# A change to a kernel

A Trainium2 kernel in Tile. Each change is traced through the code before it is run; then its result is given, and at the end why.

## The inputs

From the reference program:

~~~python
D_MODEL = 2048
BATCH = 1
SEQ = 256
DEPTH = 1
DEC_BATCH = 8
DEC_SEQ = 4
PAST_LEN = 2048
PAGE_SIZE = 128
D_MIX = D_MODEL
CONV_CH = D_MIX // 2
HGRN_WIDTH = D_MIX - CONV_CH
CONV_WIDTH = 31
HGRN_HEAD_K = 128
HGRN_HEAD_V = 128
HGRN_HEADS = HGRN_WIDTH // HGRN_HEAD_K
HGRN_CHUNK = 64
N_GROUPS = 4
EXPERTS_PER_GROUP = 8
N_EXPERTS = N_GROUPS * EXPERTS_PER_GROUP
TOP_K_IN_GROUP = 2
D_EXPERT = D_MODEL // 4
EPS = 1e-6
IN_COLS = 2 * CONV_CH + 2 * HGRN_HEADS * HGRN_HEAD_K + 2 * HGRN_HEADS * HGRN_HEAD_V
kernel_name = "hybrid_conformerconv_hgrn2_hmoe_step"
_drawn_inputs = setup_inputs
def setup_inputs(seed: int = 0) -> dict:
    key = jax.random.key(seed)
    ks = jax.random.split(key, 24)
    def nrm(k, shape, scale):
        return jax.random.normal(k, shape, jnp.float32) * scale
    return {
        'x_prompt': nrm(ks[0], (BATCH, SEQ, D_MODEL), 1.0),
        'x_sample': nrm(ks[1], (DEC_BATCH, DEC_SEQ, D_MODEL), 1.0),
        'state_conv': nrm(ks[2], (DEPTH, DEC_BATCH, CONV_WIDTH - 1, CONV_CH), 0.5),
        'state_hgrn': nrm(ks[3], (DEPTH, DEC_BATCH, HGRN_HEADS, HGRN_HEAD_K, HGRN_HEAD_V), 0.1),
        'norm_mix': 1.0 + nrm(ks[4], (DEPTH, D_MODEL), 0.02),
        'w_in': nrm(ks[5], (DEPTH, D_MODEL, IN_COLS), D_MODEL ** -0.5),
        'w_dw': nrm(ks[6], (DEPTH, CONV_WIDTH, CONV_CH), CONV_WIDTH ** -0.5),
        'b_dw': nrm(ks[7], (DEPTH, CONV_CH), 0.02),
        'ln_conv_g': 1.0 + nrm(ks[8], (DEPTH, CONV_CH), 0.02),
        'ln_conv_b': nrm(ks[9], (DEPTH, CONV_CH), 0.02),
        'lb_logits': nrm(ks[10], (DEPTH + 1, HGRN_HEADS * HGRN_HEAD_K), 0.5),
        'hgrn_norm_g': 1.0 + nrm(ks[11], (DEPTH, HGRN_HEAD_V), 0.02),
        'w_out': nrm(ks[12], (DEPTH, D_MIX, D_MODEL), D_MIX ** -0.5),
        'norm_ffn': 1.0 + nrm(ks[13], (DEPTH, D_MODEL), 0.02),
        'w_router_group': nrm(ks[14], (DEPTH, D_MODEL, N_GROUPS), D_MODEL ** -0.5),
        'b_router_group': nrm(ks[15], (DEPTH, N_GROUPS), 0.01),
        'w_router_expert': nrm(ks[16], (DEPTH, D_MODEL, N_EXPERTS), D_MODEL ** -0.5),
        'b_router_expert': nrm(ks[17], (DEPTH, N_EXPERTS), 0.01),
        'w_exp_gate': nrm(ks[18], (DEPTH, N_EXPERTS, D_MODEL, D_EXPERT), D_MODEL ** -0.5),
        'w_exp_up': nrm(ks[19], (DEPTH, N_EXPERTS, D_MODEL, D_EXPERT), D_MODEL ** -0.5),
        'w_exp_down': nrm(ks[20], (DEPTH, N_EXPERTS, D_EXPERT, D_MODEL), D_EXPERT ** -0.5),
        'norm_final': 1.0 + nrm(ks[21], (D_MODEL,), 0.02),
    }
def setup_inputs(seed=0):
    import zlib
    import numpy as np
    out = dict(_drawn_inputs(seed))
    spreads = {}
    factors = {'hgrn_norm_g': 13.645,
     'b_router_group': 200.0,
     'b_router_expert': 15.128,
     'norm_final': 20.909,
     'b_dw': 3.614,
     'ln_conv_g': 11.065,
     'ln_conv_b': 5.492,
     'norm_ffn': 4.046}
    for name, (base, spread) in spreads.items():
        noise = np.random.default_rng([zlib.crc32(name.encode()), seed]).standard_normal(out[name].shape)
        drawn = base * np.exp(spread * noise) if base else spread * noise
        out[name] = __import__('jax').numpy.asarray(drawn.astype(out[name].dtype))
    for name, factor in factors.items():
        out[name] = (out[name] * factor).astype(out[name].dtype)
    return out
~~~

## The kernel

This version passes the check below. Parts that the changes do not touch are left out, as marked.

~~~python
from contextlib import ExitStack, nullcontext
import numpy as np
import concourse.bass as bass
import concourse.tile as tile
from concourse import mybir
from concourse._compat import with_exitstack
F32 = mybir.dt.float32
F32R = mybir.dt.float32r
BF16 = mybir.dt.bfloat16
I32 = mybir.dt.int32
AF = mybir.ActivationFunctionType
ALU = mybir.AluOpType
AX = mybir.AxisListType
PSUM = bass.MemoryType.PSUM
D = 2048
KT = 16
NP = 256
NS = 32
N = NP + NS
TT = 96
NT = 3
CW = 31
NE = 32
# ... lines 24 to 42 left out
VB = 2
# ... lines 44 to 49 left out
KORD = list(range(8, 16)) + list(range(8))
EPS = 1e-6
LNEXP = "natural_log_exp_and_others"
def constants():
# ... lines 54 to 79 left out
    for i, d in enumerate((f, g)):
        o = 0
        for k, v in d.items():
# ... lines 83 to 87 left out
    m = [np.tile(x[:, (p // h) % 2 == 1], (1, 2)) for x, h in zip(m, (1, 2, 4, 8, 16))] + small
# ... lines 89 to 97 left out
def trunk_step(ctx: ExitStack, tc: tile.TileContext, a, o):
    nc = tc.nc
    V, S, G, T = nc.vector, nc.scalar, nc.gpsimd, nc.tensor
    const = ctx.enter_context(tc.tile_pool(name="const", bufs=1))
    S.preload_act_table_set(LNEXP)
    ident = const.tile([128, 128], F32, name="ident")
    S.dma_start(out=ident, in_=a["id"])
    def C(name):
        i, lo, hi = COFF[name]
        return (cr if i else cf)[:, lo:hi]
# ... lines 108 to 113 left out
    wr = const.tile([128, KT * 36 + 28], F32, name="wr")
# ... lines 115 to 118 left out
    e64 = const.tile([TT, NE], BF16, name="e64")
# ... lines 120 to 122 left out
    psz = ctx.enter_context(tc.tile_pool(name="psz", bufs=1, space=PSUM))
    ps_stack = [ExitStack()]
    ps_now = {}
    def banks(**tags):
# ... lines 127 to 129 left out
        ps_now.update(tags, pool=ps_stack[0].enter_context(tc.tile_pool(name="psb", bufs=1, space=PSUM)))
    def bank(tag):
        if tag == "z":
            return psz.tile([128, 512], F32, name=tag, tag=tag, bufs=2)
        return ps_now["pool"].tile([128, 512], F32, name=tag, tag=tag, bufs=ps_now[tag])
    banks(**PS0)
    NSLOT = {"raw": 3, "hi": 2, "lo": 2}
    slots = ctx.enter_context(tc.tile_pool(name="slots", bufs=1))
    def wslot(tag, dt=F32):
        if tag[0] == "x":
            return xsl.tile([128, 2048], F32, name=tag, tag=tag, bufs=XA if tag == "xa" else XB)
        return slots.tile([128, 2048], dt, name=tag, tag=tag, bufs=NSLOT[tag])
    def lnexp():
        return tc.issue_after(S.preload_act_table_set(LNEXP).ins)
    def rsqrt(dst, src, scale, t, n):
        m, y = t[:, 0], t[:, 1]
        V.tensor_scalar(m, src, scale, EPS, op0=ALU.mult, op1=ALU.add)
        S.activation(y, src, AF.Ln, scale=scale, bias=eps[:n])
        S.activation(y, y, AF.Exp, scale=-0.5)
        y2 = t[:, 2]
        V.tensor_mul(y2, y, y)
        V.scalar_tensor_tensor(m, y2, -0.5, m, op0=ALU.mult, op1=ALU.mult)
        V.scalar_tensor_tensor(dst, m, 1.5, y, op0=ALU.add, op1=ALU.mult)
    early, loads = [], []
    def load_cols(src, c):
        w = wslot("raw").rearrange("p (k c) -> p k c", c=128)
        loads.append(nc.sync.dma_start(out=w, in_=src[:, :, c * 128:(c + 1) * 128]).ins)
        return w
    def project(src, c, xh, xl, xf=None, tag="z"):
        w = early.pop(0) if early else load_cols(src, c)
        if xf is not None:
            ps = bank("z")
# ... lines 162 to 167 stand in the diff
            while x_end:
                order.enter_context(tc.issue_after(x_end.pop().ins))
# ... lines 170 to 184 stand in the diff
            if lane and lane[0][2]():
                try:
                    next(lane[0][1])
                except StopIteration:
                    lane.pop(0)
    def finish(upto=None):
        while any(upto in (None, name) for lane in lanes.values() for name, _, _ in lane):
            advance()
    cl = ctx.enter_context(tc.tile_pool(name="cl", bufs=1))
    def half(pool, name, tag, dt=F32):
        return pool.tile([128, 8, N], dt, name=name, tag=tag)
    def cols(*hs):
        return [h[:, k] for h in hs for k in range(8)]
# ... lines 198 to 200 left out
    c1 = s1.enter_context(tc.tile_pool(name="c1", bufs=1))
# ... lines 202 to 208 left out
    hp = s1.enter_context(tc.tile_pool(name="hp", bufs=1))
    hlo = cols(half(hp, "hla", "l0", F32R), half(hp, "hlb", "l1", F32R))
    hT = cols(half(hp, "ha", "c0"), half(hp, "hb", "c1"))
    xs = ExitStack()
    xp = xs.enter_context(tc.tile_pool(name="xp", bufs=1))
    xt = xp.tile([TT, NT, D], F32, name="xt")
    x0, x1 = a["x_prompt"][0], a["x_sample"].rearrange("b t d -> (b t) d")
    def load_x(h):
        cs = slice(h * 1024, (h + 1) * 1024)
        for t in range(2):
            nc.sync.dma_start(out=xt[:, t, cs], in_=x0[t * TT:(t + 1) * TT, cs])
        nc.sync.dma_start(out=xt[0:64, 2, cs], in_=x0[192:256, cs])
        nc.sync.dma_start(out=xt[64:96, 2, cs], in_=x1[:, cs])
# ... lines 222 to 231 left out
    early += [load_cols(w_in, c) for c in FIRST]
# ... lines 233 to 235 left out
    pb = bank("gsm")
    par_t = T.transpose(pb[:, :NPAR], prow, ident[:NPAR, :NPAR])
    V.tensor_copy(par, pb[:, :NPAR])
    nmix, bdw, lng, lnb, lbl, nffn, hng = (par[:, 0:16], par[:, 16:24], par[:, 24:32], par[:, 32:40],
# ... lines 240 to 245 left out
    def xpose(k, copy):
        pb = bank("tp")
        for t in range(NT):
            T.transpose(pb[:, t * TT:(t + 1) * TT], xt[:, t, k * 128:(k + 1) * 128], ident[:TT, :TT])
        copy(xT[k], pb[:, :N])
    for h in range(2):
        for t in range(NT):
            xv = xt[:, t, h * 1024:(h + 1) * 1024]
            if t < 2:
                S.activation(junk, xv, AF.Square, accum_out=ssq[:, t, h:h + 1])
            else:
                V.scalar_tensor_tensor(junk2, xv, 1.0, xv, op0=ALU.mult, op1=ALU.mult, accum_out=ssq[:, t, h:h + 1])
        if h == 0:
            for k in range(8):
                xpose(k, S.copy if k % 4 == 3 else V.tensor_copy)
    V.reduce_sum(rstd, ssq, axis=AX.X)
    rsqrt(rstd, rstd, 1.0 / D, rt, TT)
    pb = bank("tp")
    for t in range(NT):
        T.transpose(pb[:, t * TT:(t + 1) * TT], rstd[:, t:t + 1].to_broadcast([TT, 128]), ident[:TT, :TT])
    rb = xp.tile([128, N], F32, name="rb")
    V.tensor_copy(rb, pb[:, :N])
    with tc.issue_after(par_t.ins):
        for k in range(8, KT):
            xpose(k, S.copy)
    for k in range(KT):
        V.scalar_tensor_tensor(hT[k], xT[k], nmix[:, k:k + 1], rb, op0=ALU.mult, op1=ALU.mult)
        x_end = [S.copy(hhi[k], hT[k])]
# ... lines 274 to 279 stand in the diff
    S.copy(wdw.rearrange("p j w -> p (j w)"), pb[:, :8 * CW])
    lt = xp.tile([128, 4, 8], F32, name="lt")
    V.tensor_max(lt[:, 0], lbl[:, 0:8], lbl[:, 8:16])
    V.tensor_sub(lt[:, 1], lbl[:, 0:8], lt[:, 0])
    V.tensor_sub(lt[:, 2], lbl[:, 8:16], lt[:, 0])
    S.activation(lt[:, 1:3], lt[:, 1:3], AF.Exp)
    V.tensor_add(lt[:, 3], lt[:, 1], lt[:, 2])
    V.reciprocal(lt[:, 3], lt[:, 3])
    V.tensor_mul(lbc, lt[:, 1], lt[:, 3])
    V.tensor_scalar(oml, lbc, -1.0, 1.0, op0=ALU.mult, op1=ALU.add)
    V.tensor_scalar(nom, oml, -1.0, None, op0=ALU.mult)
# ... lines 291 to 293 left out
    wk = wk_stack.enter_context(tc.tile_pool(name="wk", bufs=1))
    def W(shape, name, bufs=2, dt=F32):
        return wk.tile(shape, dt, name=name, tag=name, bufs=bufs)
    xlg = const.tile([128, N], F32, name="xlg")
    def logits(ps, x, c):
        u = 64 * (c % 2)
        T.matmul(ps[u:u + 64, :N], wr[:, c * 36:c * 36 + 64], x, start=c < 2, stop=c >= KT - 2)
    def router_rows():
        V.memset(wr[:, KT * 36:], 0.0)
        wr3 = wr[:, :KT * 36].rearrange("p (k e) -> p k e", e=36)
        nc.sync.dma_start(out=wr3[:, :, 0:4], in_=a["w_router_group"][0].rearrange("(k p) e -> p k e", p=128))
# ... lines 305 to 311 stand in the diff
                    in_=a["state_conv"][0, :, 4:30].rearrange("b w c -> b (w c)"))
    def x_logits(_):
        router_rows()
        ps = bank("tp")
        for c in range(KT):
            logits(ps, xT[c], c)
        S.copy(xlg, ps[:, :N])
    stv = a["state_conv"][0].rearrange("(g b) w c -> (b w) g c", g=2)
    nz = [0]
    def zcol(c):
        nz[0] += 1
        return project(w_in, c, hhi, hlo, hT if nz[0] <= 2 else None)
    conv_in = {}
    npd = [0, None]
    def conv_z(j):
        stc = W([120, 2, 128], "stc")
        G.dma_start(out=stc, in_=stv[:, :, j * 128:(j + 1) * 128])
        ps = zcol(8 + j)
        sg = W([128, N], "sg")
        with tc.high_priority():
            S.activation(sg, ps, AF.Sigmoid)
        ps = zcol(j)
# ... lines 334 to 336 left out
        us = W([128, NS], "us")
        with tc.high_priority():
            V.tensor_mul(ep[:, 30:], ps[:, :NP], sg[:, :NP])
            V.tensor_mul(us, ps[:, NP:], sg[:, NP:])
        S.copy(es[:, :, 30:34], us.rearrange("p (b t) -> p b t", t=4))
        tp = bank("tp")
        for g in range(2):
            T.transpose(tp[:, g * 120:(g + 1) * 120], stc[:, g], ident[:120, :120])
        S.copy(es[:, :, 0:30], tp[:, :240].rearrange("p (b w) -> p b w", w=30))
        tp = bank("tp")
        T.transpose(tp[:30, 0:128], ep[:, NP:NP + 30], ident)
        T.matmul(tp[32:64, 0:128], us, ident, start=True, stop=True)
        uc = W([64, 128], "uc", 1)
        S.copy(uc[:30], tp[:30, 0:128])
        S.copy(uc[32:64], tp[32:64, 0:128])
# ... lines 352 to 354 left out
    def conv_taps(j):
        ep, es = conv_in.pop(j)
        if j == 0:
            catc.append(half(hp, "catc", "c0"))
        cr = catc[0][:, j]
        tot = None
        for w0 in range(0, CW - NSTT, 4):
            pd = cl.tile([128, 2, 4, NP], F32, name="pd", tag=f"t{npd[0] // 2 % 2}") if npd[0] % 2 == 0 else npd[1]
            npd[1] = pd
            pg = pd[:, npd[0] % 2]
            npd[0] += 1
            for i in range(4):
                w = w0 + i
                S.activation(pg[:, i], ep[:, w:w + NP], AF.Identity, scale=wdw[:, j, w:w + 1],
                             bias=bdw[:, j:j + 1] if w == 0 else 0.0)
            if tot is None:
# ... lines 371 to 376 left out
        for w in range(CW - NSTT, CW):
            V.scalar_tensor_tensor(cr[:, :NP], ep[:, w:w + NP], wdw[:, j, w:w + 1], cr[:, :NP],
                                   op0=ALU.mult, op1=ALU.add)
        for u in range(2):
            pr = W([128, 496], "pr", 1).rearrange("p (t b w) -> p t b w", t=2, b=8)
            for t in range(2):
                V.tensor_mul(pr[:, t], es[:, :, 2 * u + t:2 * u + t + CW],
                             wdw[:, j, None, :].to_broadcast([128, 8, CW]))
            V.reduce_sum(cr[:, NP:].rearrange("p (b t) -> p t b", t=4)[:, 2 * u:2 * u + 2], pr, axis=AX.X)
        V.tensor_scalar(cr[:, NP:], cr[:, NP:], bdw[:, j:j + 1], None, op0=ALU.add)
    catc, cath, parts_hl = [], [], []
    def split(src, j, hi, lo):
        S.copy(hi[:, j], src[:, j])
        V.tensor_sub(lo[:, j], src[:, j], hi[:, j].bitcast(F32))
    def mean(x):
        ps = bank("tp")
# ... lines 393 to 397 left out
        ps = bank("tp")
        T.matmul(ps[:, :N], C("s4").to_broadcast([128, 128]), m4, start=True, stop=True)
        return ps
    def norm_mean(_):
        craw = catc[0]
        pm = mean(lambda j: craw[:, j])
        for j in range(8):
            V.tensor_sub(craw[:, j], craw[:, j], pm[:, :N])
            sqs.append(W([128, N], "sqc", 4))
            ins = S.activation(sqs[j], craw[:, j], AF.Square)
        sqs.append(ins)
    def norm_var(_):
        sqi = sqs.pop()
# ... lines 411 to 419 left out
        S.activation(x, x, AF.Silu, scale=lng[:, j:j + 1], bias=lnb[:, j:j + 1])
# ... lines 421 to 427 left out
        ps = zcol(40 + j)
# ... lines 429 to 434 left out
    def gated(j):
        gt = grp.pop(("gt", j))
        rs = grp["rs", j // 4]
        hh = j % 4
# ... lines 439 to 458 left out
        ps = zcol(24 + j)
# ... lines 460 to 463 left out
        S.activation(fg, sg, AF.Identity, scale=oml[:, j:j + 1], bias=lbc[:, j:j + 1])
        k = W([128, N], "k")
        S.activation(k, sg, AF.Identity, scale=nom[:, j:j + 1], bias=oml[:, j:j + 1])
# ... lines 467 to 471 left out
        ps = zcol(16 + j)
# ... lines 473 to 479 left out
        ps = zcol(32 + j)
# ... lines 481 to 493 left out
    def attend(j):
        k, q, qf, v, fg, td = parts.pop(j)
        hh = j % 4
# ... lines 497 to 502 left out
        att = W([128, 3, 128], "att")
# ... lines 504 to 511 left out
        def grow(k, qf, h):
            m = N if h < 4 else NP
            n = m // (2 * h)
            k2, q2 = W([128, N], "kv", VB), W([128, N], "qv", VB)
# ... lines 516 to 533 left out
        k1, qf1 = grow(k, qf, 1)
# ... lines 535 to 539 left out
        k2, qf2 = grow(k1, qf1, 2)
# ... lines 541 to 580 left out
        tp = bank("tp").rearrange("p (a b) -> p a b", b=128)
# ... lines 582 to 611 left out
    def sample(gi):
# ... lines 613 to 615 left out
        att = W([128, 32], "atts", 1)
# ... lines 617 to 640 left out
    def pair_state(p, up=None):
        gps, qes = grp["ps"], grp["q"]
        hs = (2 * p, 2 * p + 1)
# ... lines 644 to 650 left out
        for b in range(8):
            for h in hs:
                hh = h % 4
# ... lines 654 to 657 left out
        for h in hs:
            V.tensor_mul(s0[h], s0[h], dec[:, h, :, None].to_broadcast([128, 8, 128]))
            for u in range(2):
                pn = bank("att")
# ... lines 662 to 672 left out
    def sample_out(gi, tok, att4):
# ... lines 674 to 679 left out
        S.copy(cath[0][:, gi * 4:gi * 4 + 4, NP:], po[:, 0:128].rearrange("p (h t) -> p h t", t=32))
        sq = W([128, 128], "sqs", 1)
        sqi = S.activation(sq, po[:, 0:128], AF.Square)
        T.matmul(gps[:, 488:489], sq, on128[:, 0:1], start=True, stop=True)
        grp["ms", gi] = gps
        grp["msi", gi] = sqi
    late = []
    def later(f, urge=False):
        def run(j):
            with tc.high_priority() if urge else nullcontext():
# ... lines 690 to 696 left out
    for step in ("h0 H0 c0 h1 H1 x t0 c1 h2 H2 t1 c2 h3 H3 t2 c3 s0 R0 h4 H4 t3 c4 h5 H5 p2 t4 c5 c6 h6 H6 t5 c7 t6 h7 H7 t7 R1 g0 a0 g1 a1 m v g2 a2 g3 a3 f0 f1 f2 f3 f4 f5 f6 f7 g4 g5 a4 a5 g6 g7 a6 a7").split():
        kind, j = step[0], int(step[1:] or 0)
        if kind in beside:
            lane = "a" if kind == "a" else "m" if kind in "mvf" else "H"
            ready = (lambda j=j: ("rs", j // 4) in grp) if kind == "a" else lambda: True
            lanes[lane].append((step, beside[kind](j), ready))
# ... lines 703 to 711 left out
    sm = ctx.enter_context(tc.tile_pool(name="sm", bufs=1))
    acc = sm.tile([TT, NT, D], F32, name="acc")
    xsl = ctx.enter_context(tc.tile_pool(name="xs", bufs=1))
    p2 = ExitStack()
    w2 = p2.enter_context(tc.tile_pool(name="w2", bufs=1))
    chi, clo = cols(chc, parts_hl[0]), cols(clc, parts_hl[1])
    for t in range(2):
        nc.sync.dma_start(out=acc[:, t], in_=x0[t * TT:(t + 1) * TT])
    nc.sync.dma_start(out=acc[0:64, 2], in_=x0[192:256])
    nc.sync.dma_start(out=acc[64:96, 2], in_=x1)
    ssq2 = sm.tile([TT, NT, KT], F32, name="ssq2")
    w_out = a["w_out"][0].rearrange("(k p) c -> p k c", p=128)
    prl = bank("o")
# ... lines 725 to 736 left out
    npm = sm.tile([128, KT], F32, name="npm")
    nc.sync.dma_start(out=npm.rearrange("p (q i) -> p q i", i=4),
                      in_=a["norm_ffn"].rearrange("l (q p i) -> p (l q) i", p=128, i=4))
    def wlast(es, q, cuts):
        ws = [xslot().rearrange("p (k c) -> p k c", c=512) for _ in es]
        for i in range(cuts):
            ks = slice(i * 4 // cuts, (i + 1) * 4 // cuts)
            for w, e in zip(ws, es):
                src = wlv[bass.ds(e, 1), q, :, ks].rearrange("e p k c -> (e p) k c")
                nc.sync.dma_start(out=w[:, ks], in_=src)
# ... lines 747 to 751 left out
            return ahead.pop((which, who(e), q))
        view = (wgv, wuv, wdv[:, q // 2])[which]
        i = q % 2 if which == 2 else q
        w = xslot(over).rearrange("p (k c) -> p k c", c=1024 if which == 2 else 512)
        src = view[e, i] if isinstance(e, int) else view[bass.ds(e, 1), i].rearrange("e p k c -> (e p) k c")
        queue.dma_start(out=w, in_=src)
        return w
    ltok, ldec = late
# ... lines 760 to 766 stand in the diff
                              in_=a["state_hgrn"][0, :, 4 + hh].rearrange("b d v -> d b v"))
    def late_scale():
        for hh in range(4):
            V.tensor_mul(ls0[hh // 2][:, hh % 2], ls0[hh // 2][:, hh % 2],
# ... lines 771 to 798 stand in the diff
            which, q, e = i // 2 % 2, i // 4, i % 2
        else:
            n = len(es)
# ... lines 802 to 812 stand in the diff
        tp = bank("tp").rearrange("p (a b) -> p a b", b=128)
# ... lines 814 to 831 stand in the diff
        if c == LATE + 5:
            with tc.issue_after(vi.ins):
                late_scale()
# ... lines 835 to 845 stand in the diff
        return w2.tile(shape, dt, name=name)
    def b3(x, n):
        return x[:, :, None].to_broadcast([TT, NT, n])
    rs2 = sv([TT, NT], "rs2")
    rt2 = sv([TT, 3, NT], "rt2")
    V.reduce_sum(rs2, ssq2, axis=AX.X)
    with ahead_ln:
        rsqrt(rs2, rs2, 1.0 / D, rt2, TT)
    lg = sv([TT, NT, 36], "lg")
    V.tensor_add(xlg, xlg, prl[:, :N])
    tp = bank("tp")
    for t in range(NT):
        sel = T.matmul(tp[:TT, t * 36:(t + 1) * 36], xlg[:, t * TT:(t + 1) * TT], C("sel"), start=True, stop=True)
    for t in range(NT):
        V.scalar_tensor_tensor(lg[:, t], tp[:TT, t * 36:(t + 1) * 36], rs2[:, t:t + 1], rbias,
                               op0=ALU.mult, op1=ALU.add)
# ... lines 862 to 873 stand in the diff
    V.reduce_max(gm, gl, axis=AX.X)
    ohg = sv([TT, NT, 4], "ohg")
    V.tensor_tensor(ohg, gl, b3(gm, 4), op=ALU.is_equal)
    V.scalar_tensor_tensor(ohg, ohg, -1000.0, iot[:, None, :4].to_broadcast([TT, NT, 4]), op0=ALU.mult, op1=ALU.add)
    gf = tv([TT, NT], "gf")
    V.tensor_reduce(gf, ohg, axis=AX.X, op=ALU.min)
    V.tensor_tensor(ohg, ohg, b3(gf, 4), op=ALU.is_equal)
# ... lines 881 to 883 left out
    el = sv([TT, NT, 8], "el")
    V.reduce_sum(el, eg, axis=AX.X)
# ... lines 886 to 890 left out
    V.scalar_tensor_tensor(bf1, df1, 0.0, C("tri8")[:TT, None, :].to_broadcast([TT, NT, 64]),
                           op0=ALU.is_equal, op1=ALU.mult)
    V.scalar_tensor_tensor(bf1, df1, 0.0, bf1, op0=ALU.is_gt, op1=ALU.add)
    od = sv([TT, NT, 8], "od")
    V.reduce_sum(od, bf, axis=AX.X)
    def b4(x):
        return x.to_broadcast([TT, NT, 4, 8])
    pk = sv([TT, 3, NT, 8], "pk")
    V.tensor_scalar(pk[:, 2], od, 1.5, None, op0=ALU.is_lt)
    mb = tv([TT, NT, NE], "mb", BF16)
    V.tensor_mul(mb.rearrange("p t (g e) -> p t g e", e=8), b4(pk[:, 2, :, None, :]), b4(ohg[:, :, :, None]))
    nm = tv([TT, NT, 2], "nm")
    V.tensor_scalar(nm, mb[:, :, 0:2], -float(EXB), float(EXB), op0=ALU.mult, op1=ALU.add)
    pr, pn = bank("o"), bank("tp")
    for t in range(NT):
        T.matmul(pr[:TT, t * NE:(t + 1) * NE], onb, e64, start=True, stop=False)
        for u in range(t):
            T.matmul(pr[:TT, t * NE:(t + 1) * NE], onb, mb[:, u], start=False, stop=False)
# ... lines 909 to 914 stand in the diff
    key = sv([TT, 2, NT], "key")
    rows = sv([128, 4, N], "rows")
    xei = sv([1, 2 * XPAIRS + 1], "xei", I32)
    eid = sv([1, NE - NST], "eid", I32)
    def weights():
        ge = sv([TT, NT, 4], "ge")
        V.tensor_sub(ge, gl, b3(gm, 4))
        S.activation(ge, ge, AF.Exp)
        v1, v2 = sv([TT, NT], "v1"), sv([TT, NT], "v2")
        V.reduce_max(v1, el, axis=AX.X)
        V.tensor_mul(od, pk[:, 1], el)
        V.reduce_sum(v2, od, axis=AX.X)
        pt = sv([TT, NT], "pt")
        V.reduce_sum(pt, ge, axis=AX.X)
        V.reciprocal(pt, pt)
        wts = sv([TT, 2, NT], "wts")
        dd = sv([TT, NT], "dd")
# ... lines 932 to 938 left out
    def slot_rows(wts):
        for i, src in enumerate((key[:, 0], key[:, 1], wts[:, 0], wts[:, 1])):
            pb = bank("z")
            for t in range(NT):
                in_turn(T.transpose, pb[:, t * TT:(t + 1) * TT], src[:, t:t + 1].to_broadcast([TT, 128]), ident[:TT, :TT])
            nc.any.tensor_copy(rows[:, i], pb[:, :N])
    p2.close()
    ek = ctx.enter_context(tc.tile_pool(name="ek", bufs=1))
    def X(shape, name, bufs=2, dt=F32):
        return ek.tile(shape, dt, name=name, tag=name, bufs=bufs)
    last_mm = [None]
    def in_turn(f, *args, **kw):
        with tc.issue_after(last_mm[0]) if last_mm[0] is not None else nullcontext():
            i = f(*args, **kw)
        last_mm[0] = i.ins
        return i
    def mm(*args, **kw):
        return in_turn(T.matmul, *args, **kw)
    def keys():
# ... lines 958 to 973 stand in the diff
        rk = e3[:, 0:m]
        nj = e3[:, m:2 * m]
        V.scalar_tensor_tensor(nj, cnt[:, NST:], float(NE), iot[:, :m], op0=ALU.mult, op1=ALU.subtract)
        gt = e2[:, 96:96 + m * m].rearrange("p (e f) -> p e f", f=m)
        V.tensor_tensor(gt, nj[:, None, :].to_broadcast([TT, m, m]), nj[:, :, None].to_broadcast([TT, m, m]),
                        op=ALU.is_gt)
        V.reduce_sum(rk, gt, axis=AX.X)
        V.tensor_copy(cap, C("cap")[:TT])
        V.tensor_copy(base, C("base")[:TT])
        t1 = e3[:, 2 * m:3 * m]
        V.tensor_scalar(t1, rk, 2 * NDP - 0.5, -0.5 * CAP, op0=ALU.is_ge, op1=ALU.mult)
        V.tensor_add(cap[:, NST:], cap[:, NST:], t1)
        V.tensor_scalar(t1, rk, 0.5 * CAP, NDP * float(CAP), op0=ALU.mult, op1=ALU.min)
        V.scalar_tensor_tensor(t1, rk, 0.5 * CAP, t1, op0=ALU.mult, op1=ALU.add)
        V.tensor_scalar(base[:, NST:], t1, float(NST * CAP), None, op0=ALU.add)
        nx4 = e2[:, 96 + m * m:96 + m * m + 4 * NE].rearrange("p (e i) -> p e i", i=4)
        V.scalar_tensor_tensor(far, cnt, float(CAP), cap, op0=ALU.add, op1=ALU.subtract)
        V.tensor_tensor(nx4, far[:, :, None].to_broadcast([TT, NE, 4]),
                        C("thr")[:TT, None, :].to_broadcast([TT, NE, 4]), op=ALU.is_gt)
        V.reduce_sum(far, nx4, axis=AX.X)
        xs1 = e3[:, 4 * m:4 * m + NE + 1]
        V.memset(xs1[:, 0:1], 0.0)
        V.tensor_tensor_scan(xs1[:, 1:], C("ones")[:TT], far, 0.0, op0=ALU.mult, op1=ALU.add)
        V.tensor_add(lim, C("base")[:TT], cap)
        V.tensor_sub(shift, base, C("base")[:TT])
        V.scalar_tensor_tensor(far, xs1[:, :NE], float(CAP), lim, op0=ALU.mult, op1=ALU.subtract)
        V.scalar_tensor_tensor(far, far, float(EXB), shift, op0=ALU.add, op1=ALU.subtract)
        k3 = e3[:, 100:100 + 18].rearrange("p (a i t) -> p a i t", a=3, i=2)
        for n, v in enumerate((lim, shift, far)):
            V.tensor_mul(pd.rearrange("p i t e -> p (i t) e"), oh.rearrange("p i t e -> p (i t) e"),
                         v[:, None, :].to_broadcast([TT, 2 * NT, NE]))
            V.reduce_sum(k3[:, n], pd, axis=AX.X)
        V.tensor_tensor(k3[:, 0], key, k3[:, 0], op=ALU.is_ge)
        V.tensor_mul(k3[:, 0], k3[:, 0], k3[:, 2])
        V.tensor_add(key, key, k3[:, 1])
        V.tensor_add(key, key, k3[:, 0])
        return rk, xs1, gt
    def ids(rk, xs1, gt):
        m = NE - NST
        g = gt[0:1]
        V.tensor_tensor(g, rk[0:1, None, :].to_broadcast([1, m, m]),
                        C("iota")[0:1, 0:m, None].to_broadcast([1, m, m]), op=ALU.is_equal)
        V.tensor_mul(g, g, C("iota")[0:1, None, NST:NE].to_broadcast([1, m, m]))
# ... lines 1017 to 1020 left out
        xid = ek.tile([1, n, NE], F32, name="xid", tag="hid", bufs=1)
        V.tensor_tensor(xid, xs1[0:1, None, 1:].to_broadcast([1, n, NE]),
                        C("iota")[0:1, 0:n, None].to_broadcast([1, n, NE]), op=ALU.is_le)
        V.reduce_sum(xe[:, m:m + n], xid, axis=AX.X)
        V.tensor_scalar(xe[:, m:m + n], xe[:, m:m + n], float(NE - 1), None, op0=ALU.min)
        V.tensor_copy(xe[:, m + n:m + n + 1], xs1[0:1, NE:NE + 1])
        V.tensor_copy(xei, xe[:, m:m + n + 1])
    class Block:
# ... lines 1029 to 1032 left out
        def rows(self, u):
            return slice(self.w * u, self.w * (u + 1))
# ... lines 1035 to 1046 left out
        def gather(self, q):
            if q == 0:
                self.xg = cl.tile([128, KT, 128], F32, name="xg", tag="t3")
            pb = bank("tp").rearrange("p (a b) -> p a b", b=128)
            for i in range(4):
                k = 4 * q + i
                for t in range(NT):
                    mm(pb[:, i], h2[t][:, k * 128:(k + 1) * 128], self.P[:, t], start=t == 0, stop=t == NT - 1)
            return V.tensor_mul(self.xg[:, 4 * q:4 * q + 4], pb, npm[:, 4 * q:4 * q + 4, None].to_broadcast([128, 4, 128]))
        def gu(self, vi, q):
# ... lines 1057 to 1059 left out
            for i in range(4):
                k = 4 * q + i
                for u, w in enumerate(ws):
                    mi = mm(self.pg[vi][self.rows(u)], self.xg[:, k, self.rows(u)], w[:, i],
                            start=k == 0, stop=k == KT - 1)
            return mi
        def slots(self):
            sc = X([128, 1], "sc")
            V.tensor_scalar(sc, C("pcol"), float(self.base), None, op0=ALU.add)
            pj = X([128, N], "pj", 1)
            self.wc = wc = X([128, 3], "wc")
            for i in range(2):
                V.scalar_tensor_tensor(pj, rows[:, i], sc, rows[:, 2 + i], op0=ALU.is_equal, op1=ALU.mult,
                                       accum_out=wc[:, i:i + 1])
# ... lines 1074 to 1082 left out
        def turn(self):
            pb = bank("tp").rearrange("p (a b) -> p a b", b=128)
            for f in range(4):
                in_turn(T.transpose, pb[:, f], self.hid[:, f * 128:(f + 1) * 128], ident)
            self.hd = X([128, 4, 128], "hd", 1)
            S.copy(self.hd, pb)
        def down(self, h, g):
            if g == 0:
                self.py = [bank("o") for _ in range(2)]
            ws = [wload(2, e, 2 * h + g, self.over) for e in self.e]
            for k in range(2):
                f = 2 * g + k
                for c in range(2):
                    for u, w in enumerate(ws):
                        mm(self.py[c][self.rows(u)], self.hd[:, f, self.rows(u)],
                           w[:, k, c * 512:(c + 1) * 512], start=f == 0, stop=f == 3)
        def out(self, c, py):
            yh, yl = X([128, 512], "yh", 2, F32R), X([128, 512], "yl", 2, F32R)
            S.activation(yh, py, AF.Copy, scale=self.wc[:, 2:3])
            V.scalar_tensor_tensor(yl, py, self.wc[:, 2:3], yh.bitcast(F32), op0=ALU.mult, op1=ALU.subtract)
            self.y[c] = (yh, yl)
        def combine(self, c, tags):
            ps = [bank(tags[t]) for t in range(NT)]
            for t in range(NT):
                for i, y in enumerate(self.y[c]):
                    mm(ps[t][:TT], self.PT[:, t * TT:(t + 1) * TT], y, start=i == 0, stop=i == 1)
            for t in range(NT):
                av = acc[:, t, c * 512:(c + 1) * 512]
                V.tensor_add(av, av, ps[t][:TT])
    CT = ("z", "z", "tp")
# ... lines 1113 to 1121 left out
        py = p.py
        p.combine(1, CT)
        return py
    def pair_alone(p):
        p.onehot()
        p.gather(0)
        for vi in range(2):
            for q in range(4):
                p.gu(vi, q)
                if vi == 0 and q < 3:
# ... lines 1132 to 1135 left out
        py = pair_down(p)
        for c in (2, 3):
            p.out(c, py[c - 2])
            p.combine(c, CT)
    def in_a_row(ps, first=False, last=False):
        prev, py = None, None
        for n, p in enumerate(ps):
            end = last and n == len(ps) - 1
            nxt = ps[n + 1] if n + 1 < len(ps) else None
            if n == 0:
# ... lines 1146 to 1154 stand in the diff
            for i, (vi, q) in enumerate(steps):
                p.gu(vi, q)
# ... lines 1157 to 1163 stand in the diff
                            ids(*k)
                if prev is not None and i < 2:
                    prev.out(2 + i, py[i])
                    prev.combine(2 + i, CT)
                if i == 3:
                    if nxt is not None:
                        nxt.onehot()
                    if end:
                        final_weights()
                    if first and n == 0:
# ... lines 1174 to 1179 left out
            if nxt is not None:
# ... lines 1181 to 1183 left out
            if nxt is not None:
                nxt.gather(2)
            py = pair_down(p, (lambda: nxt.gather(3)) if nxt is not None else lambda: None)
# ... lines 1187 to 1190 left out
    def last_down(p, si):
        with tc.issue_after(si.ins):
            fin["pre"] = lnexp()
        p.turn()
        for c in range(4):
            ws = wlast(p.e, c, CUTS if c >= CUT0 else 1)
            py = bank("o")
            for f in range(4):
                for u, w in enumerate(ws):
# ... lines 1200 to 1202 left out
            for t in range(NT):
                pz = fin["pz"][t] if c == 3 else bank("att" if (3 * c + t) % 2 else "z")
                for i, y in enumerate((yh, yl)):
                    mm(pz[:TT], p.PT[:, t * TT:(t + 1) * TT], y, start=i == 0 and c < 3, stop=i == 1)
                if c < 3:
                    av = acc[:, t, c * 512:(c + 1) * 512]
                    V.tensor_add(av, av, pz[:TT])
            final_chunk(c)
            if c == 2:
                fin["pz"] = [bank(tag) for tag in ("att", "z", "att")]
                for t in range(NT):
                    mm(fin["pz"][t][:TT], ident[:TT, :TT], acc[:, t, 3 * 512:], start=True, stop=False)
    fin = {}
    def final_weights():
        row = cl.tile([1, D], F32, name="nfr", tag="t0")
        G.dma_start(out=row, in_=a["norm_final"][None, :])
        one = X([1, TT], "one", 1)
        V.memset(one, 1.0)
        fin["nf"] = cl.tile([TT, D], F32, name="nf", tag="t1")
        for c in range(4):
            pz = bank("z")
            T.matmul(pz[:TT], one, row[:, c * 512:(c + 1) * 512], start=True, stop=True)
            S.copy(fin["nf"][:, c * 512:(c + 1) * 512], pz[:TT])
        fin["jk"] = cl.tile([TT, 4, 512], F32, name="jk", tag="t2")
        fin["fs"] = X([TT, NT, 4], "fs", 1)
    def final_chunk(c):
        cs = slice(c * 512, (c + 1) * 512)
        nf, jk, fs = fin["nf"], fin["jk"], fin["fs"]
        for t in range(NT):
            av = acc[:, t, cs] if c < 3 else fin["pz"][t][:TT]
            S.activation(jk[:, t], av, AF.Square, accum_out=fs[:, t, c:c + 1])
            if c < 3:
                V.tensor_mul(av, av, nf[:, cs])
# ... lines 1236 to 1238 left out
        V.reduce_sum(rf, fs, axis=AX.X)
# ... lines 1240 to 1297 left out
    last_mm[0] = None
# ... lines 1299 to 1327 left out
~~~

## The check

Each version is built for the chip and then run in the instruction-level simulator with its race detector on. The run must end, and the outputs must be finite and agree with the reference within bounds. A version can fail by a data race, a semaphore race, a deadlock, NaN or inf, wrong values, a read of memory that it has not written, or a refusal by the build. The simulator fills memory that was never written with NaN and refuses most reads of bytes that still belong to an earlier tile. Tile gives a tile its slot at its first write; tiles of one tag take their slots in the order in which the code first writes them, while other ready work may be reordered; a deadlock over slots is found when the kernel is built. The race detector takes semaphore waits and drains, with what follows from them, as order. Queue order serves between TensorE's matmuls and transposes, except in the row-tile case below; on another engine it does not order a compute instruction's write after an earlier compute instruction's read, whatever the distance. It also counts as data races, when nothing orders them, two engines on one PSUM bank and 32-partition quadrant, reads included; two matmuls from different row tiles of one tiling mode into one bank and quadrant; and two Pool instructions in which different Q7 cores both read or both write the same 16 partitions, the cores being counted from each operand's start partition. A wait on an engine's compute instruction covers its earlier compute instructions. Most reads of SBUF or PSUM bytes last written under another tensor's name are refused, padding included.

## Change 1, to the kernel above

~~~diff
--- before.py
+++ after.py
@@ -162,6 +162,11 @@
             for k in range(KT):
                 T.matmul(ps[:, :N], w[:, k], xf[k], start=k == 0, stop=k == KT - 1)
             return ps[:, :N]
+        whl = halves(w)
+        ps = bank(tag)
+        products(ps, whl, xh, xl, KORD)
+        return ps[:, :N]
+    def halves(w):
         wh = wslot("hi", F32R).rearrange("p (k c) -> p k c", c=128)
         wl = wslot("lo", F32R).rearrange("p (k c) -> p k c", c=128)
         with tc.high_priority(LOPRI), ExitStack() as order:
@@ -170,15 +175,18 @@
             for h in range(NSPLIT):
                 ks = slice(h * KT // NSPLIT, (h + 1) * KT // NSPLIT)
                 S.copy(wh[:, ks], w[:, ks])
-                V.tensor_sub(wl[:, ks], w[:, ks], wh[:, ks].bitcast(F32))
-        ps = bank(tag)
-        for i, k in enumerate(KORD):
-            T.matmul(ps[:, :N], wh[:, k], xh[k], start=i == 0, stop=False)
+                lo_last[0] = V.tensor_sub(wl[:, ks], w[:, ks], wh[:, ks].bitcast(F32)).ins
+        return wh, wl
+    lo_last = [None]
+    def products(ps, whl, xh, xl, ks, first=True, last=True):
+        wh, wl = whl
+        for i, k in enumerate(ks):
+            T.matmul(ps[:, :N], wh[:, k], xh[k], start=first and i == 0, stop=False)
             T.matmul(ps[:, :N], wh[:, k], xl[k], start=False, stop=False)
-            T.matmul(ps[:, :N], wl[:, k], xh[k], start=False, stop=i == KT - 1)
+            mi = T.matmul(ps[:, :N], wl[:, k], xh[k], start=False, stop=last and i == len(ks) - 1)
             if i % SIDE == SIDE - 1:
                 advance()
-        return ps[:, :N]
+        return mi
     lanes = {"H": [], "m": [], "a": []}
     def advance():
         for lane in lanes.values():
@@ -274,6 +282,7 @@
     for k in range(KT):
         i = V.tensor_sub(hlo[k], hT[k], hhi[k].bitcast(F32))
     x_end.append(i)
+    x_last = i.ins
     pb = bank("gsm")
     for j in range(8):
         T.transpose(pb[:, j * CW:(j + 1) * CW], wdr[:, j * 128:(j + 1) * 128], ident[:CW, :CW])
@@ -305,7 +314,8 @@
         nc.sync.dma_start(out=wr3[:, :, 4:36], in_=a["w_router_expert"][0].rearrange("(k p) e -> p k e", p=128))
         nc.sync.dma_start(out=rbias[:, 0:4], in_=a["b_router_group"].to_broadcast([TT, 4]))
         nc.sync.dma_start(out=rbias[:, 4:36], in_=a["b_router_expert"].to_broadcast([TT, 32]))
-        V.tensor_mul(wr3, wr3, nffn[:, :, None].to_broadcast([128, KT, 36]))
+        with tc.issue_after(x_last):
+            V.tensor_mul(wr3, wr3, nffn[:, :, None].to_broadcast([128, KT, 36]))
         nc.sync.dma_start(out=cr, in_=a["cr"])
         V.memset(onb, 1.0)
         nc.sync.dma_start(out=o["new_conv_sample"][0, :, 0:26].rearrange("b w c -> b (w c)"),
@@ -760,7 +770,6 @@
     lt2 = [wslot("xb") for _ in range(3)]
     ls0 = [x.rearrange("p (h b v) -> p h b v", h=2, b=8) for x in (lt2[0], lt2[2])]
     lvx = lt2[1][:, :1024].rearrange("p (b v) -> p b v", b=8)
-    lkm = lt2[1][:, 1024:1536].rearrange("p (h d) -> p h d", h=4)
     def late_loads():
         for hh in range(4):
             nc.sync.dma_start(out=ls0[hh // 2][:, hh % 2],
@@ -771,28 +780,30 @@
                          ldec[:, hh, :, None].to_broadcast([128, 8, 128]))
         V.tensor_mul(lvx, ltok[:, None, 1].to_broadcast([128, 8, 128]),
                      C("bv2")[:, :, None].to_broadcast([128, 8, 128]))
-        V.tensor_mul(lkm, ltok[:, None, 0].to_broadcast([128, 4, 128]),
-                     C("hm2")[:, :, None].to_broadcast([128, 4, 128]))
     def late_out(hh):
         G.dma_start(out=o["new_hgrn_sample"][0, :, 4 + hh].rearrange("b d v -> d b v"), in_=ls0[hh // 2][:, hh % 2])
-    def late_state(hh, tag, whole):
-        pns = []
+    def late_products(hs, tags, whole):
+        pns = {(hh, u): bank(tag) for (hh, u), tag in zip([(hh, u) for u in range(2) for hh in hs], tags)}
+        for (hh, u), pn in pns.items():
+            r = slice(32 * hh, 32 * hh + 32)
+            mi = T.matmul(pn, ltok[r, 0], lvx[r, 4 * u:4 * u + 4], start=True, stop=not whole)
+        if whole:
+            for (hh, u), pn in pns.items():
+                mi = T.matmul(pn, ident, late_part(hh, u), start=False, stop=True)
+        return pns, mi
+    def late_part(hh, u):
+        return ls0[hh // 2][:, hh % 2, 4 * u:4 * u + 4]
+    def late_take(hh, pns, whole):
         for u in range(2):
-            su = ls0[hh // 2][:, hh % 2, 4 * u:4 * u + 4]
-            pn = bank(tag)
-            T.matmul(pn, lkm[:, hh], lvx[:, 4 * u:4 * u + 4], start=True, stop=not whole)
-            if whole:
-                T.matmul(pn, ident, su, start=False, stop=True)
-                S.copy(su, pn.rearrange("p (b v) -> p b v", v=128))
-            pns.append(pn)
-        if whole:
-            late_out(hh)
-        return pns
-    def late_add(hh, pns):
-        for u, pn in enumerate(pns):
-            su = ls0[hh // 2][:, hh % 2, 4 * u:4 * u + 4]
-            V.tensor_add(su, su, pn.rearrange("p (b v) -> p b v", v=128))
+            su, pn = late_part(hh, u), pns[hh, u].rearrange("p (b v) -> p b v", v=128)
+            if whole == "scalar":
+                i = S.copy(su, pn)
+            elif whole:
+                i = V.tensor_copy(su, pn)
+            else:
+                i = V.tensor_add(su, su, pn)
         late_out(hh)
+        return i
     ahead = {}
     def load_ahead(i, es=None, queue=nc.sync):
         if es is None:
@@ -802,11 +813,22 @@
             which, q, e = i // (4 * n), i % (4 * n) // n, es[i % n]
         ahead[which, who(e), q] = wload(which, e, q, queue=queue)
     xcs = {}
-    def out_chunk(c):
-        with tc.high_priority() if c < 2 else nullcontext():
-            ps = project(w_out, c, chi, clo, tag=("z", "z", "att", "att")[c % 4])
+    def out_copy(c, ps):
         xcs[c] = w2.tile([128, N], F32, name="xc", tag="xc", bufs=3)
         V.tensor_copy(xcs[c], ps)
+    def out_chunk(c):
+        out_copy(c, project(w_out, c, chi, clo, tag=("z", "z", "att", "att")[c % 4]))
+    def out_first():
+        with tc.high_priority():
+            pw = [(bank("z"), halves(load_cols(w_out, c))) for c in range(2)]
+            k1, k2, k3 = KORD[:6], KORD[8:], KORD[6:8]
+            for ps, whl in pw:
+                mi = products(ps, whl, chi, clo, k1, last=False)
+            for c, (ps, whl) in enumerate(pw):
+                with tc.issue_after(mi.ins):
+                    products(ps, whl, chi, clo, k2, first=False, last=False)
+                    mi = products(ps, whl, chi, clo, k3, first=False)
+                out_copy(c, ps[:, :N])
     def out_rest(c):
         xc = xcs.pop(c)
         logits(prl, xc, c)
@@ -814,18 +836,24 @@
         for t in range(NT):
             T.transpose(tp[:TT, t], xc[:, t * TT:(t + 1) * TT], ident)
         cs = slice(c * 128, (c + 1) * 128)
-        vi = V.tensor_add(acc[:, :, cs], acc[:, :, cs], tp[:TT, 0:3])
-        jk = w2.tile([TT, 128], F32, name="jk", tag="jk", bufs=2)
+        with tc.issue_after(lo_last[0]) if c == 0 else nullcontext():
+            vi = V.tensor_add(acc[:, :, cs], acc[:, :, cs], tp[:TT, 0:3])
+        jk = [w2.tile([TT, 128], F32, name="jk", tag="jk", bufs=2) for _ in range(2 if c == KT - 1 else 1)]
         for t in range(NT):
-            sqi = S.activation(jk, acc[:, t, cs], AF.Square, accum_out=ssq2[:, t, c:c + 1])
+            av = acc[:, t, cs]
+            if c == KT - 1 and t == 0:
+                V.scalar_tensor_tensor(jk[1], av, 1.0, av, op0=ALU.mult, op1=ALU.mult, accum_out=ssq2[:, t, c:c + 1])
+            else:
+                sqi = S.activation(jk[0], av, AF.Square, accum_out=ssq2[:, t, c:c + 1])
         return vi, sqi
-    for c in range(KT):
+    out_first()
+    for c in range(2, KT):
         out_chunk(c)
-        if c == 0:
-            continue
-        if c >= 2:
-            for d in (0, 1) if c == 2 else (c - 1,):
-                vi, sqi = out_rest(d)
+        for d in () if c == 2 else (0, 1, 2, 3) if c == 3 else (c,):
+            if c == KT - 1:
+                with tc.issue_after(sqi.ins):
+                    ahead_ln = lnexp()
+            vi, sqi = out_rest(d)
         if c == LATE:
             with tc.issue_after(loads[-1]):
                 late_loads()
@@ -835,11 +863,6 @@
         if PRE <= c < PRE + XA + XB - 3:
             with tc.issue_after(loads[-1]):
                 load_ahead(c - PRE)
-    with tc.issue_after(sqi.ins):
-        ahead_ln = lnexp()
-    out_rest(KT - 1)
-    for hh in range(2):
-        late_state(hh, "z", True)
     def sv(shape, name, dt=F32):
         return sm.tile(shape, dt, name=name)
     def tv(shape, name, dt=F32):
@@ -862,12 +885,18 @@
     h2 = [cl.tile([TT, D], F32, name=f"h2{t}", tag=f"t{t}") for t in range(NT)]
     def by_four(x, inner):
         return x.rearrange("a (q p i) -> a q i p" if inner else "a (q i p) -> a q i p", p=128, i=4)
+    with tc.issue_after(sel.ins):
+        late_01, _ = late_products((0, 1), ("z", "att", "z", "att"), True)
+    taken = None
     for q in range(4):
         us = slice(q * 512, q * 512 + 512)
         for t in range(NT):
-            h2_last = S.activation(by_four(h2[t][:, us], 0), by_four(acc[:, t, us], 1), AF.Copy, scale=rs2[:, t:t + 1])
-    with tc.issue_after(sel.ins):
-        late_pn = [late_state(2, "att", False), late_state(3, "z", False)]
+            with tc.issue_after(taken) if taken is not None else nullcontext():
+                h2_last = S.activation(by_four(h2[t][:, us], 0), by_four(acc[:, t, us], 1), AF.Copy,
+                                       scale=rs2[:, t:t + 1])
+        if q == 0:
+            with tc.issue_after(h2_last.ins):
+                taken = late_take(0, late_01, "scalar").ins
     iot = C("iota")[:TT]
     gl = lg[:, :, 0:4]
     gm = sv([TT, NT], "gm")
@@ -909,6 +938,9 @@
         T.matmul(pr[:TT, t * NE:(t + 1) * NE], trib, mb[:, t], start=False, stop=True)
     for u in range(NT):
         T.matmul(pn[:TT, :NE], onb, mb[:, u], start=u == 0, stop=u == NT - 1)
+    places = sv([TT, 4 * NE], "places")
+    S.copy(places[:, :3 * NE], pr[:TT, :3 * NE])
+    S.copy(places[:, 3 * NE:], pn[:TT, :NE])
     place = pr[:TT, 0:96].rearrange("p (t e) -> p t e", e=NE)
     key01 = sv([TT, NT, 2], "key01")
     V.tensor_add(key01, nm, place[:, :, 0:2])
@@ -958,16 +990,14 @@
         def E(tag):
             return ek.tile([TT, 288 if tag in ("pj", "PT") else 512], F32, name="k" + tag, tag=tag, bufs=1)
         e1, e2, e3, e4 = E("hid"), E("hd"), E("pj"), E("PT")
-        V.tensor_copy(e2[:, 0:96], pr[:TT, 0:96])
-        cnt = e4[:, 0:NE]
-        V.tensor_copy(cnt, pn[:TT, :NE])
+        cnt = places[:, 3 * NE:]
         oh = e1[:, 0:192].rearrange("p (i t e) -> p i t e", i=2, e=NE)
         pd = e1[:, 192:384].rearrange("p (i t e) -> p i t e", i=2, e=NE)
         for i in range(2):
             V.tensor_scalar(pk[:, i], od, float(i), None, op0=ALU.is_equal)
             V.tensor_mul(oh[:, i].rearrange("p t (g e) -> p t g e", e=8), b4(pk[:, i, :, None, :]),
                          b4(ohg[:, :, :, None]))
-        V.tensor_mul(pd, oh, e2[:, 0:96].rearrange("p (t e) -> p t e", e=NE)[:, None].to_broadcast([TT, 2, NT, NE]))
+        V.tensor_mul(pd, oh, places[:, :3 * NE].rearrange("p (t e) -> p t e", e=NE)[:, None].to_broadcast([TT, 2, NT, NE]))
         V.reduce_sum(key, pd, axis=AX.X)
         m = NE - NST
         cap, base, lim, shift, far = (e4[:, i * NE:(i + 1) * NE] for i in range(1, 6))
@@ -1146,9 +1176,15 @@
                 pi = p.onehot()
                 if first:
                     with tc.issue_after(pi.ins):
-                        for hh, pns in enumerate(late_pn):
-                            late_add(2 + hh, pns)
+                        late_take(1, late_01, True)
                 g0 = p.gather(0)
+                if first:
+                    with tc.issue_after(last_mm[0]):
+                        late_23, lm = late_products((2, 3), ("z", "o", "z", "o"), False)
+                    last_mm[0] = lm.ins
+                    with tc.issue_after(g0.ins):
+                        for hh in (2, 3):
+                            k0 = late_take(hh, late_23, False)
             steps = [(vi, q) for vi in range(2) for q in range(4)]
             if n == 0 and first:
                 steps = [(vi, q) for q in range(4) for vi in range(2)]
@@ -1157,7 +1193,7 @@
                 if n == 0 and vi == 0 and q < 3:
                     g1 = p.gather(q + 1)
                     if first and q == 0:
-                        with tc.issue_after(g0.ins):
+                        with tc.issue_after(k0.ins):
                             k = keys()
                         with tc.issue_after(g1.ins), tc.issue_after(h2_last.ins):
                             wts = weights()
~~~

### Trace

1. Hunks in order.
- `project` is split into `halves` (tags hi, lo, 2 slots each) and `products`; `lo_last` records the last `tensor_sub`.
- `x_last` is recorded; the `wr3` scaling is issued after it.
- `lkm` and its multiply are removed.
- `late_products`/`late_take` replace `late_state`/`late_add`: 32-partition slices of `ltok` and `lvx`, one bank per (head, half).
- `out_first` interleaves chunks 0 and 1 in two z banks.
- `out_rest`: issue edge for c=0; for c=15 a second `jk` tile and one VectorE square-sum into `ssq2`.
- The chunk loop starts at 2; rests are regrouped (tag xc, 3 slots); `lnexp` moves inside.
- Heads 0, 1 run after `sel` in z, att, z, att; head 0 is copied out by ScalarE among the `h2` writes.
- New `places` [96, 128] in `sm`, copied from `pr` (o) and `pn` (tp); `keys` reads it.
- `in_a_row`: head 1 taken; heads 2, 3 in z, o, z, o; `keys` issued after `k0`.

2. Does `products` keep `project` unchanged? With `KORD`, first and last true: start at i=0, stop at i=15, `advance` at the same points. `lo_last = [None]` is bound before the first call. The matmul sequence is identical.

3. Does `out_first` cover every k once? `KORD` is 8..15, 0..7. k1 = 8..13, k2 = 0..7, k3 = 14, 15: sixteen values. `start=first and i == 0` fires only at k=8; stop fires at k=15. The Trainium skill, PSUM — Partial Sum Buffer, warns that a second start in the same bank and quadrant clears the first group's bits. Here each group has its own `bank("z")` (bufs=2), both live, so two banks. Both chunks hold hi and lo together: 2 of 2 slots, raw 2 of 3. The issue chain is chunk 0 k1, chunk 1 k1, chunk 0 rest, chunk 1 rest, which has no cycle. Whether lanes are empty at `advance` lies in lines 703 to 711, left out.

4. Four `xc` tiles in three slots: deadlock? xc0, xc1 come from `out_first`, xc2 at c=2 (no rest), xc3 at c=3 before rests 0..3. The copy into xc3 needs xc0 released. Readers of xc0 are `logits(prl, xc, 0)` and three transposes into a tp bank, all on TensorE, depending on xc0, `wr` and a free tp slot. None needs xc3 or a VectorE instruction traced after it. The edge `issue_after(lo_last[0])` puts the add of rest 0 behind chunk 3's `tensor_sub`, which needs chunk 1's hi/lo slots, freed by `out_first` matmuls. From c=4 to 15 each `xc` is consumed in its own trip. The wait resolves.

5. Are all rests run, in order? 0, 1, 2, 3, then 4..15. `logits` starts at c=0 (partitions 0–63) and c=1 (64–127) and stops at 14 and 15, as before. At c=15 `sqi` comes from rest 14, the same anchor as the old `lnexp`. There `jk[1]` is written first by VectorE (t=0), `jk[0]` by ScalarE (t=1, 2); two tiles, two slots. `ssq2[:, 0, 15]` gets the sum of av·1·av, the form already used for `ssq`, so all 3×16 entries are written before `reduce_sum`.

6. The loop no longer visits c=1, where `c == LATE` and `PRE <= c` used to be tested. `LATE` and `PRE` are in lines left out; the printed lines show no skipped load.

7. Are the sliced matmuls legal and right? For hh=0..3, `r` is 0:32, 32:64, 64:96, 96:128; `ltok[r, 0]` is [32, 128], `lvx[r, 4u:4u+4]` is [32, 4, 128], output [128, 512], one bank. The Trainium skill, TensorE: Matmul & The Clock Gate, allows tile rows at 0/32/64/96 matching the operands' start partition; both operands start at 32·hh. The slice equals the old mask if `hm2` selected partitions 32·hh to 32·hh+31. The layout `(h t)` with t=32 in `sample_out` fits that, and the definitions of `hm2` and of the dtype of `ltok` are left out. `lvx` is written by `late_scale` before these reads.

8. Do two row tiles share a bank? The dictionary order is (0,0) z, (1,0) att, (0,1) z, (1,1) att; later (2,0) z, (3,0) o, (2,1) z, (3,1) o. Each `bank(tag)` is a separate live tile written by one 32-row tile. For heads 0 and 1, `T.matmul(pn, ident, late_part(hh, u), start=False, stop=True)` follows into the same bank with 128 rows, another tiling mode, so the counted case of two row tiles of one mode does not arise. The first matmul sets the bits over all 128 partitions × 512 columns, so the second accumulates. When head 2 takes the z slots that head 0 used, the release passes through the ScalarE copies, which waited on the matmuls: ordered by semaphore.

9. PSUM slots. Head 0 holds both z slots until `late_take(0, ..., "scalar")`, after the three q=0 `h2` writes, which need `acc` and `rs2`. Head 1 holds two att slots until after `onehot`; the old head 2 held two att tiles to that same point, so att has at least 2. Heads 2, 3 need two z and two o. `down` holds two o tiles, so o has at least 2. `prl` ends at `V.tensor_add(xlg, xlg, prl[:, :N])`; the printed readers of `pr` are now the `places` copy and the `key01` add, both ahead of `in_a_row`. This matters because `keys` is issued after `k0`, which needs the o slots; `keys` no longer reads `pr` or `pn`, so no cycle forms. `slot_rows` gets z after head 2's adds.

10. Two engines on `pr`: `S.copy(places[:, :3 * NE], pr...)` and the VectorE `key01` add read one bank. Both access the same tile, and Tile serializes two engines on one bank within a tensor, so a wait separates them. `pn` has only the ScalarE reader.

11. Unwritten reads? `places` columns 0–95 and 96–127 are both written before `keys`. `e2[:, 0:96]` and `e4[:, 0:32]` lose their writes; the remaining views start at `e2[:, 96:]` and `range(1, 6)` of `e4`, each written before use. Growth is 512 bytes per partition; the total cannot be formed. Each head gets one `late_out` after both halves: heads 0, 1 as product plus state through `ident`, heads 2, 3 by `V.tensor_add(su, su, pn)`. The overwrite of `su` follows the `ident` matmul that read it, since it consumes that matmul's bank.

12. Weighing. No fault follows from the printed lines. Open risks, in order: the c=1 trip dropped against unseen `LATE`/`PRE`; the 32-row then 128-row write into one bank; the unseen `hm2` layout. The riskiest new access is the row-tiled matmul, closed by `pns = {(hh, u): bank(tag) ...}`, which gives each row tile its own bank. The version is expected to pass.

Verdict before the run: it passes the check (chance of passing: 69 in 100).

### Result

The version passed the check.

## Why change 1 passed

A near version deadlocked:

~~~text
DeadlockException: Deadlock detected!
Tile nfr_10172 (needed by I-10173, InstDMACopy from kernel.py::1254) is waiting for a slot of tag 't0' of pool 'cl' (bufs=1); all of that tag's slots are held by h20_6204.
Tile one_12251 (needed by I-12252, InstMemset from kernel.py::1256) is waiting for a slot of tag 'one' (without tag= or offset=, a tile's tag is its name) of pool 'ek' (bufs=1); all of that tag's slots are held by one_10174.
Tile xb_10552 (needed by I-10553, InstDMACopy from kernel.py::767) is waiting for a slot of tag 'xb' (without tag= or offset=, a tile's tag is its name) of pool 'xs' (bufs=5); all of that tag's slots are held by xb_10356, xb_10357, xb_10461, xb_10462, xb_10463.
[cut]
~~~

From that version to this one:

~~~diff
--- before.py
+++ after.py
@@ -1181,6 +1181,6 @@
                 if first:
                     with tc.issue_after(last_mm[0]):
-                        late_23, last = late_products((2, 3), ("z", "o", "z", "o"), False)
-                    last_mm[0] = last.ins
+                        late_23, lm = late_products((2, 3), ("z", "o", "z", "o"), False)
+                    last_mm[0] = lm.ins
                     with tc.issue_after(g0.ins):
                         for hh in (2, 3):
~~~

The change holds because `in_a_row(ps, first=False, last=False)` keeps its parameter `last`. The new call binds its matmul to `lm`, so `end = last and n == len(ps) - 1` still follows the caller's flag.

The near version wrote `late_23, last = late_products(...)`. From n=1 on, `last` was an instruction object, and `end` turned true on the final block of the `first` row. `final_weights()` was then traced there as well as later.

The message shows both calls: `one_12251` waits for tag 'one' (bufs=1), held by `one_10174`. It also shows `nfr_10172` waiting for tag 't0' of pool 'cl' (bufs=1), held by `h20_6204`. `one_10174` cannot be released, since its matmuls read `row`, which has no slot. `h2[0]` is likely still owed to later `gather` matmuls that sit behind this stall. The 'xb' wait is likely a consequence; the message is cut before the cycle closes.

The rule comes from the code and the message: a bufs=1 tag gives its slot to the next tile only after the holder's last reader. `final_weights` reuses t0 in the passing kernel too, guarded by `if end:`; the calls that set `last` are not printed. A chip run: not run.

The trace in hindsight. Steps 4, 8 and 9 carried the forecast: xc slots, one bank per row tile, z/att/o slots. The trace never checked the new names in `in_a_row` against its parameters, so it missed the place where the near version broke: `lm` beside `last`. Steps 3 (lanes), 6 (`LATE`, `PRE`), 7 (`hm2`, `ltok`) and 11 (space) rested on left-out lines; step 9 inferred the att and o slot counts from other code; step 10 relied on Tile's ordering of the `pr` readers. The pass settles these for the build and the simulator, the 32-row then 128-row write into one bank included, and nothing for the chip.

To carry over. When a change adds an assignment inside a function, compare each new name with the function's parameters and with later conditions such as `end = last and ...`. A rebound flag can trace a block early that takes a bufs=1 tag still held by a live tile.
